# A change to a kernel

A Trainium2 kernel in Tile. Each change is traced through the code before it is run; then its result is given, and at the end why.

## The inputs

From the reference program:

~~~python
D_MODEL = 1024
BATCH = 1
SEQ = 128
DEPTH = 2
DEC_BATCH = 1
DEC_SEQ = 512
PAST_LEN = 128
GRID_W = 64
ROPE_BASE = 10000.0
EPS = 1e-6
Q_BLOCK = 128
H_A = 4
DK_A = 64
DV_A = 128
GATE_RANK = 16
GATE_TAU = 16.0
CHUNK = 64
W_A = H_A * DV_A
H_B = 8
Q_RANK = 384
KV_RANK = 256
NOPE_B = 64
ROPE_B = 32
V_B = 64
QK_B = NOPE_B + ROPE_B
W_B = H_B * V_B
H_C = 4
D_C = 64
W_C = H_C * 2 * D_C
D_FF = 4 * D_MODEL
N_BRANCH = 3
IN_WIDTHS = (H_A * DK_A, H_A * DK_A, W_A, W_A, 2 * GATE_RANK, Q_RANK, KV_RANK, ROPE_B, H_C * 2 * D_C, H_C * 2 * D_C, W_C, N_BRANCH * D_MODEL)
IN_COLS = sum(IN_WIDTHS)
kernel_name = 'hybrid_gla_mla_diff_prefix_dit_step'
~~~

The reference program's inputs, by name, type and shape:

~~~text
x_prompt: float32 [1, 128, 1024]
x_sample: float32 [1, 512, 1024]
state_gla: float32 [1, 2, 2, 4, 64, 128]
cache_mla_ckv: float32 [1, 2, 128, 256]
cache_mla_krope: float32 [1, 2, 128, 32]
cache_diff_k: float32 [1, 2, 128, 4, 2, 64]
cache_diff_v: float32 [1, 2, 128, 4, 128]
c: float32 [1, 1024]
c_ctx: float32 [1024]
w_mod: float32 [2, 1024, 6144]
b_mod: float32 [2, 6144]
g_norm1: float32 [2, 1024]
g_norm2: float32 [2, 1024]
w_in: float32 [2, 1024, 6848]
w_gla_a2: float32 [2, 2, 16, 256]
b_gla_a: float32 [2, 2, 256]
g_gla_out: float32 [2, 128]
g_mla_qa: float32 [2, 384]
g_mla_kva: float32 [2, 256]
w_mla_uq: float32 [2, 384, 768]
w_mla_uk: float32 [2, 256, 512]
w_mla_uv: float32 [2, 256, 512]
g_mla_q: float32 [2, 96]
g_mla_k: float32 [2, 96]
g_diff_q: float32 [2, 64]
g_diff_k: float32 [2, 64]
lam_qk: float32 [2, 4, 64]
g_diff_sub: float32 [2, 128]
w_o_gla: float32 [2, 512, 1024]
w_o_mla: float32 [2, 512, 1024]
w_o_diff: float32 [2, 512, 1024]
w_out: float32 [2, 1024, 1024]
w_mlp1: float32 [2, 1024, 4096]
w_mlp2: float32 [2, 4096, 1024]
~~~

## The kernel

This version passes the check below. Parts that the changes do not touch are left out, as marked.

~~~python
import math
from contextlib import ExitStack, contextmanager
import numpy as np
import concourse.bacc as bacc
import concourse.bass as bass
import concourse.tile as tile
from concourse import mybir
from concourse.bass_utils import run_bass_kernel_spmd
F32 = mybir.dt.float32
F32R = mybir.dt.float32r
I32 = mybir.dt.int32
U8 = mybir.dt.uint8
AF = mybir.ActivationFunctionType
ALU = mybir.AluOpType
AX = mybir.AxisListType
PSUM = bass.MemoryType.PSUM
DRAM = bass.MemoryType.DRAM
D = 1024
DEPTH = 2
NL = 512
NP = 128
T = NL + NP
EPS = 1e-6
GRID_W = 64
HALVES = ((0, 256), (256, 640))
PARTS = (((0, 256, 0),), ((256, 512, 0), (512, 640, 1)))
LEVELS = (64, 32, 16, 8, 4, 2)
VEC = 32
TAGS = {
# ... lines 30 to 35 left out
    "ya": ("gla", 2), "yb": ("yb", 2), "yc": ("dif", 3), "pd0": ("dif", 4), "pd1": ("dif", 2), "gth": ("gth", 3),
    "qdn": ("lat", 5), "kvn": ("lat", 5), "junk": ("lat", 1), "ckvc": ("lat", 1), "latp": ("lat", 2),
    "latq": ("latT", 6), "latk": ("latT", 4),
    "gla_q": ("gla", 1), "gla_k": ("gla", 1), "gla_es": ("gla", 1), "gla_p": ("gla", 10), "gla_v": ("gla", 5),
    "wa2": ("gla", 1), "aT": ("gla", 2), "gla_t0": ("gla", 2), "gla_t1": ("gla", 2),
    "gla_t2": ("gla", 2), "gla_A": ("gla", 2), "gla_o": ("gla", 2),
    **{f"gla_z{h}": ("gla", 1) for h in LEVELS},
    "mla_sq": ("mla", 1), "mla_v": ("mla", 6), "mla_kn": ("mla", 6), "mla_qn": ("mla", 5),
    "mla_pp": ("mla", 1), "mla_qh": ("mla", 2), "mla_ql": ("mla", 2), "mla_kh": ("mla", 2), "mla_kl": ("mla", 2),
    "pt": ("att", 4), "mla_th": ("mla", 2), "mla_tl": ("mla", 2), "mla_tmp": ("mla", 1), "mla_tmp2": ("mla", 1),
    "rt1_32": ("tab", 1), "rt2_32": ("tab", 1), "rt1_64": ("dif", 1), "rt2_64": ("dif", 1),
    "tabdq": ("dif", 1), "tabdk": ("dif", 1), "df_q": ("dif", 5), "df_k": ("dfr", 5), "df_v": ("dif", 10),
    "df_sq": ("dif", 1), "df_qh": ("dif", 2), "df_ql": ("dif", 2), "df_kh": ("dif", 2), "df_kl": ("dif", 2),
    "df_kc": ("dif", 2), "df_vc": ("dif", 2), "df_at": ("dif", 3), "df_pp0": ("dif", 1), "df_pp1": ("dif", 1),
    "df_atp": ("dif", 2), "df_ysq": ("dif", 1), "df_yn": ("dif", 2),
    "yin": ("mrg", 2), "yh": ("mrg", 4), "yl": ("mrg", 4), "th": ("mrg", 2), "mh": ("mo", 8), "ml": ("mo", 8),
    "xin": ("xin", 2), "mjunk": ("mj", 1), "uh": ("mlp", 8), "ul": ("mlp", 8), "relu": ("mlp", 3),
}
PSB = {"pm": {"condb": 1, "g": 4}, "pgla": {"g": 2, "go": 4, "gt": 2}, "patt": {"g": 3, "sc": 2, "y": 1}}
ROW = 448
class Net:
    def __init__(self, nc, tc, a):
        self.nc, self.tc, self.a = nc, tc, a
    def S(self, shape, dt, name):
        pool, bufs = TAGS[name] if name in TAGS else ("small", 2)
        return self.pools[pool].tile(list(shape), dt, name=name, tag=name, bufs=bufs)
    def P(self, shape, name):
        if name == "t":
            name = "g"
        return self.ps.tile(list(shape), F32, name=name, tag=name, bufs=PSB[self.psn][name])
    def load_w(self, src, shape, eng=None):
        nc = self.nc
        raw = self.S(shape, F32, "wraw")
        nc.sync.dma_start(raw, src)
        hi = self.S(shape, F32R, "whi")
        lo = self.S(shape, F32R, "wlo")
        nc.scalar.copy(hi, raw)
        (eng or nc.vector).tensor_tensor(lo, raw, hi.bitcast(F32), op=ALU.subtract)
        return hi, lo
    def mm3(self, out, wh, wl, xh, xl, first, last):
        mm = self.nc.tensor.matmul
        mm(out, wh, xh, start=first, stop=False)
        mm(out, wh, xl, start=False, stop=False)
        mm(out, wl, xh, start=False, stop=last)
    def gemm(self, out, ws, hs, c0, c1):
        n = len(hs)
        for k in range(n):
            (wh, wl), (xh, xl) = ws[k], hs[k]
            self.mm3(out, wh, wl, xh[:, c0:c1], xl[:, c0:c1], k == 0, k == n - 1)
    def gemm_nat(self, out, ws, hs, t0):
        n = len(hs)
        for k in range(n):
            (wh, wl), (xh, xl) = ws[k], hs[k]
            self.mm3(out, xh[:, t0:t0 + 128], xl[:, t0:t0 + 128], wh, wl, k == 0, k == n - 1)
    def rsqrt(self, out, ss, inv_n, n):
        nc = self.nc
        v = self.S([128, n], F32, f"rq_v{n}")
        nc.vector.tensor_scalar(v, ss, inv_n, EPS, op0=ALU.mult, op1=ALU.add)
        t = self.S([128, n], F32, f"rq_t{n}")
        nc.vector.tensor_scalar(t.bitcast(I32), v.bitcast(I32), 1, None, op0=ALU.logical_shift_right)
        nc.vector.tensor_scalar(out.bitcast(I32), t.bitcast(I32), -1.0, float(0x5F3759DF), op0=ALU.mult, op1=ALU.add)
        for _ in range(3):
            nc.vector.tensor_tensor(t, out, out, op=ALU.mult)
            nc.vector.scalar_tensor_tensor(t, t, -0.5, v, op0=ALU.mult, op1=ALU.mult)
            nc.vector.scalar_tensor_tensor(out, t, 1.5, out, op0=ALU.add, op1=ALU.mult)
    def split(self, src, n_free, hi, lo):
        nc = self.nc
        nc.scalar.copy(hi, src)
        nc.vector.tensor_tensor(lo, src, hi.bitcast(F32), op=ALU.subtract)
    def fill(self, n):
        while n > 0 and self.fillq:
            if next(self.fillq[0], self) is self:
                self.fillq.pop(0)
            else:
                n -= 1
    @staticmethod
    def drain(g):
        for _ in g:
            pass
    def consts(self):
        nc, a = self.nc, self.a
        C = lambda shape, name, dt=F32: self.cst.tile(list(shape), dt, name=name)
        self.ident = C([128, 128], "ident")
        nc.sync.dma_start(self.ident, a["ident"])
        self.vec = C([128, DEPTH, VEC], "vec")
        nc.sync.dma_start(self.vec, a["vec"])
        self.bmod = C([128, DEPTH, 48], "bmod")
        nc.sync.dma_start(self.bmod, a["bmod"])
        self.one = C([128, 1], "one")
        nc.vector.memset(self.one, 1.0)
        self.modv = [C([128, 48, 2], f"modv{l}") for l in range(DEPTH)]
        self.moda = [C([128, 48, 2], f"moda{l}") for l in range(DEPTH)]
    def consts2(self):
        nc, a = self.nc, self.a
        C = lambda shape, name, dt=F32: self.cst.tile(list(shape), dt, name=name)
        self.tri = C([128, 128], "tri")
        nc.sync.dma_start(self.tri, a["tri"])
        self.mask = C([128, len(LEVELS), 128], "mask", U8)
        for i in range(len(LEVELS)):
            m = self.S([128, 128], F32, "maskf")
            nc.sync.dma_start(m, a["mask"][:, i])
            nc.vector.tensor_copy(self.mask[:, i], m)
        self.rope = C([128, 4, 192], "rope")
        nc.sync.dma_start(self.rope, a["rope"])
    def cond(self):
        nc = self.nc
        if self.csil is None:
            self.csil = self.cst.tile([128, 16], F32, name="csil")
            nc.sync.dma_start(self.csil, self.a["cond"])
            th = self.S([128, 16], F32, "cth")
            nc.scalar.activation(th, self.csil, AF.Tanh, scale=0.5)
            nc.vector.scalar_tensor_tensor(self.csil, th, 1.0, self.csil, op0=ALU.add, op1=ALU.mult)
            nc.vector.tensor_scalar(self.csil, self.csil, 0.5, None, op0=ALU.mult)
        cb = self.P([128, 16, 128], "condb")
        for j in range(16):
            nc.tensor.matmul(cb[:, j], self.csil[:, j:j + 1].to_broadcast([128, 128]), self.ident)
        self.condb = cb.rearrange("p (s j) n -> p s (j n)", s=2)
    def mod_tile(self, l, i):
        nc = self.nc
        w = self.S([128, 1024], F32, "wraw")
        nc.sync.dma_start(w, self.a["wmod"][l, i])
        for s in range(2):
            junk = self.S([128, 1024], F32, "mjunk")
            nc.vector.tensor_tensor_reduce(
                out=junk, in0=w, in1=self.condb[:, s], scale=1.0, scalar=0.0,
                op0=ALU.mult, op1=ALU.add, accum_out=self.modv[l][:, i, s:s + 1])
        if i % 8 == 7:
            self.mod_fin(l, i // 8)
    def mod_tile_pe(self, i):
        nc = self.nc
        w = self.S([128, 8, 128], F32, "wraw")
        nc.sync.dma_start(w, self.a["wmods"][i])
        p = self.P([128, 512], "g")
        for k in range(8):
            nc.tensor.matmul(p[:, 0:2], w[:, k], self.csil[:, k::8], start=(k == 0), stop=(k == 7))
        nc.scalar.copy(self.modv[0][:, 8 + i], p[:, 0:2])
        if i == 7:
            self.mod_fin(0, 1)
    def mod_fin(self, l, kind):
        nc = self.nc
        sl = slice(kind * 8, kind * 8 + 8)
        nc.vector.tensor_tensor(
            self.moda[l][:, sl], self.modv[l][:, sl],
            self.bmod[:, l, sl].unsqueeze(2).to_broadcast([128, 8, 2]), op=ALU.add)
        if kind in (1, 4):
            g0 = 0 if kind == 1 else 8
            nc.vector.scalar_tensor_tensor(
                self.moda[l][:, sl], self.moda[l][:, sl], 1.0,
                self.vec[:, l, g0:g0 + 8].unsqueeze(2).to_broadcast([128, 8, 2]), op0=ALU.add, op1=ALU.mult)
        if kind == 2:
            nc.vector.tensor_scalar(self.moda[l][:, sl], self.moda[l][:, sl], 0.5, None, op0=ALU.mult)
    def mod_some(self, n):
        for _ in range(n):
            if self.pending:
                self.mod_tile(*self.pending.pop(0))
    def stat_begin(self):
        self.sq = self.S([128, T], F32, "sqacc")
        self.sq_first = {0: True, 1: True}
    def stat_add(self, x, half):
        nc = self.nc
        c0, c1 = HALVES[half]
        if self.sq_first[half]:
            nc.scalar.activation(self.sq[:, c0:c1], x[:, c0:c1], AF.Square)
            self.sq_first[half] = False
            return
        t = self.S([128, 384], F32, "sqt")
        nc.scalar.activation(t[:, :c1 - c0], x[:, c0:c1], AF.Square)
        nc.vector.tensor_tensor(self.sq[:, c0:c1], self.sq[:, c0:c1], t[:, :c1 - c0], op=ALU.add)
    def norm(self, l, which, xs):
        nc = self.nc
        oa, ob = (8, 0) if which == 0 else (32, 24)
        hh = [self.S([128, T], F32R, "hh") for k in range(8)]
        hl = [self.S([128, T], F32R, "hl") for k in range(8)]
        for half, (c0, c1) in enumerate(HALVES):
# ... lines 210 to 218 left out
            for k in range(8):
# ... lines 220 to 227 left out
                nc.scalar.copy(hh[k][:, c0:c1], t[:, :n])
                (nc.gpsimd if k % 2 else nc.vector).tensor_tensor(
                    hl[k][:, c0:c1], t[:, :n], hh[k][:, c0:c1].bitcast(F32), op=ALU.subtract)
        return list(zip(hh, hl))
# ... lines 232 to 249 left out
    def rope_tables(self, which):
        nc = self.nc
        for nm, g0, n, o in which:
            cs = self.S([128, 4, 2, n], F32, f"tab{nm}")
            g = self.row[:, g0:g0 + n]
            nc.gpsimd.tensor_tensor(
                cs[:, :, 0], self.rope[:, :, o:o + n], g.unsqueeze(1).to_broadcast([128, 4, n]), op=ALU.mult)
            q = n // 4
            gs = g.rearrange("p (a b c) -> p a b c", a=2, b=2)
            for tt in range(4):
                sv = self.rope[:, tt, o + n:o + 2 * n].rearrange("p (a b c) -> p a b c", a=2, b=2)
                dv = cs[:, tt, 1].rearrange("p (a b c) -> p a b c", a=2, b=2)
                for b in range(2):
                    nc.gpsimd.tensor_tensor(dv[:, :, b], sv[:, :, b], gs[:, :, 1 - b], op=ALU.mult)
            self.tab[nm] = cs
    def rotate(self, out, x, tab, tt, grp, n, eng):
# ... lines 266 to 278 left out
    def proj_tail(self, l, h):
        nc = self.nc
        w = [self.load_w(self.a["wn2"][l, j], [128, 4, 192]) for j in range(2)]
        ws = [(w[k // 4][0][:, k % 4], w[k // 4][1][:, k % 4]) for k in range(8)]
        self.qdn = [self.S([128, 384], F32, "qdn") for t in range(5)]
        self.krn = self.S([128, 5, 32], F32, "krn")
        self.aan = self.S([128, 5, 33], F32, "aan")
        nc.vector.memset(self.aan[:, :, 32:33], 1.0)
        for tt in range(5):
            p = self.P([128, 512], "g")
            self.gemm_nat(p[:, :192], ws, h, tt * 128)
            nc.scalar.copy(self.qdn[tt][:, 256:384], p[:, 0:128])
            nc.vector.tensor_copy(self.krn[:, tt], p[:, 128:160])
            nc.vector.tensor_copy(self.aan[:, tt, 0:32], p[:, 160:192])
        nc.sync.dma_start(self.a["o_kr"][l], self.krn[:, 4])
    def proj_nat(self, l, idx, h, outs):
        nc = self.nc
        w = [self.load_w(self.a["wn"][l, idx, j], [128, 4, 256]) for j in range(2)]
        ws = [(w[k // 4][0][:, k % 4], w[k // 4][1][:, k % 4]) for k in range(8)]
        for tt in range(5):
            p = self.P([128, 512], "g")
            self.gemm_nat(p[:, :256], ws, h, tt * 128)
            nc.scalar.copy(outs[tt], p[:, :256])
            yield
# ... lines 303 to 336 left out
    def gla_r(self, l, h, js):
        nc = self.nc
        for j in js:
            w = self.load_w(self.a["wfm"][l, 4 + j], [128, 8, 128])
            ws = [(w[0][:, k], w[1][:, k]) for k in range(8)]
            for c0, c1 in HALVES:
                p = self.P([128, 512], "g")
                n = c1 - c0
                self.gemm(p[:, :n], ws, h, c0, c1)
                t = self.S([128, 384], F32, "gth")
                nc.scalar.activation(t[:, :n], p[:, :n], AF.Tanh, scale=0.5)
                nc.vector.scalar_tensor_tensor(t[:, :n], t[:, :n], 1.0, p[:, :n], op0=ALU.add, op1=ALU.mult)
                nc.sync.dma_start(self.yr[:, j, c0:c1], t[:, :n])
                yield
# ... lines 351 to 401 left out
    def gla_chunk(self, l, c):
# ... lines 403 to 406 left out
        A = self.S([128, 4, 128], F32, "gla_A")
        def lv(ap, h):
            return ap.rearrange("p a (n u h) -> p a n u h", u=2, h=h)
        for li, h in enumerate(LEVELS + (1,)):
            n = 64 // h
            dt = self.S([128, 4, 128], F32, "gla_t0")
            mid = lv(pi, h)[:, :, :, 0, h - 1:h].to_broadcast([128, 4, n, h])
            d5, f5 = lv(dt, h), lv(pf, h)
            for hd in range(1):
                nc.gpsimd.tensor_tensor(d5[:, :, :, 1], f5[:, :, :, 1], mid, op=ALU.subtract)
                nc.gpsimd.tensor_tensor(d5[:, :, :, 0], mid, f5[:, :, :, 0], op=ALU.subtract)
            nc.scalar.activation(dt, dt, AF.Exp)
            kt = self.S([128, 4, 128], F32, "gla_t1")
            qt = self.qz[h] if h > 1 else self.S([128, 4, 128], F32, "gla_t2")
            k5, q5 = lv(kt, h), lv(qt, h)
            ki, qi = lv(k, h), lv(q, h)
            for r, u in ((0, 1), (64, 0)):
                rs = slice(r, r + 64)
                nc.vector.tensor_tensor(q5[rs, :, :, u], qi[rs, :, :, u], d5[rs, :, :, u], op=ALU.mult)
                if h == 1:
                    nc.scalar.mul(q5[rs, :, :, 1 - u], qi[rs, :, :, 1 - u], 2.0)
                    nc.gpsimd.memset(k5[rs, :, :, u], 0.0)
                    nc.vector.tensor_copy(k5[rs, :, :, 1 - u], ki[rs, :, :, 1 - u])
            if h > 1:
# ... lines 431 to 434 left out
            if li == 0:
                nc.scalar.copy(A, p)
            else:
                nc.vector.copy_predicated(A, self.mask[:, li - 1].unsqueeze(1).to_broadcast([128, 4, 128]), p)
        if c < 4:
            ei = self.S([128, 4, 128], F32, "gla_t0")
            nc.gpsimd.tensor_tensor(
                ei[64:128], pi[64:128, :, 127:128].to_broadcast([64, 4, 128]), pf[64:128], op=ALU.subtract)
            nc.scalar.activation(ei[64:128], ei[64:128], AF.Exp)
# ... lines 444 to 446 left out
        for hd in range(4):
            nc.tensor.matmul(o[:, hd], A[:, hd], self.v[c][:, hd * 128:hd * 128 + 128], start=True, stop=(c == 4))
            if c < 4:
                nc.tensor.matmul(o[:, hd], ei[:, hd], self.st[c][:, hd], start=False, stop=True)
        sq = self.S([128, 4, 128], F32, "gla_o")
        nc.scalar.activation(sq, o, AF.Square)
# ... lines 453 to 464 left out
        nc.sync.dma_start(self.yd[0][:, :, cs], y)
    def gla_chunks(self, l):
        self.qz = {}
        for h in LEVELS:
            z = self.S([128, 4, 128], F32, f"gla_z{h}")
            zv = z.rearrange("p a (n u h) -> p a n u h", u=2, h=h)
            nc = self.nc
            nc.gpsimd.memset(zv[0:64, :, :, 0], 0.0)
            nc.gpsimd.memset(zv[64:128, :, :, 1], 0.0)
            self.qz[h] = z
        for c in range(5):
            self.gla_chunk(l, c)
            self.fill(3)
    def mla_down(self, l, h):
        nc = self.nc
        self.kvn = [self.S([128, 256], F32, "kvn") for t in range(5)]
        self.drain(self.proj_nat(l, 2, h, self.kvn))
        self.drain(self.proj_nat(l, 3, h, [q[:, 0:256] for q in self.qdn]))
    def mla_latent(self, l):
        nc = self.nc
        ss = self.S([128, 3, 5], F32, "mla_ss")
        for tt in range(5):
            for i, (src, n) in enumerate(((self.qdn[tt], 384), (self.kvn[tt], 256), (self.krn[:, tt], 32))):
                j = self.S([128, 384], F32, "junk")
                nc.scalar.activation(j[:, :n], src, AF.Square, accum_out=ss[:, i, tt:tt + 1])
        self.sskr = self.S([128, 6], F32, "sskr")
        nc.vector.tensor_copy(self.sskr[:, 0:4], ss[:, 2, 0:4])
# ... lines 492 to 501 left out
        for i in range(5):
            isq = i < 3
            src, f = (self.qdn, i) if isq else (self.kvn, i - 3)
            g = self.vec[:, l, (17 if isq else 20) + f:][:, 0:1]
            n = T if isq else T + 128
            hi = self.S([128, n], F32R, "latq" if isq else "latk")
            lo = self.S([128, n], F32R, "latq" if isq else "latk")
            p = self.P([128, 4, 128], "t")
            for tt in range(4):
# ... lines 511 to 524 left out
            if isq:
                self.qdT.append((hi, lo))
            else:
                self.ckvT.append((hi, lo))
                nc.sync.dma_start(self.a["o_ckv"][l, :, f], f32)
        self.krg = self.S([128, 6, 32], F32, "krg")
        krc = self.S([128, 32], F32, "krc")
        nc.sync.dma_start(krc, self.a["krc"][l])
        j = self.S([128, 384], F32, "junk")
        nc.scalar.activation(j[:, :32], krc, AF.Square, accum_out=self.sskr[:, 4:5])
        gk = self.row[:, 160:192]
        for tt in range(4):
            self.rotate(self.krg[:, tt:tt + 1], self.krn[:, tt:tt + 1], "mk", tt, 1, 32, nc.gpsimd)
        nc.gpsimd.tensor_tensor(self.krg[:, 4], krc, gk, op=ALU.mult)
        nc.gpsimd.tensor_tensor(self.krg[:, 5], self.krn[:, 4], gk, op=ALU.mult)
    def mla_keys(self, l, grp):
        nc = self.nc
# ... lines 542 to 549 left out
        rq = self.S([128, 5, 4], F32, "mla_rq")
        self.up[grp] = (qn, kn, rq)
        for kt in range(6):
            p = self.P([128, 512], "g")
# ... lines 554 to 603 left out
    def softmax(self, sc, rq, out, tag):
        nc = self.nc
        nm = self.S([128, 1], F32, f"sm_m")
        ax = AX.XY if len(sc.shape) == 3 else AX.X
        nc.vector.tensor_reduce(out=nm, in_=sc, axis=ax, op=ALU.max, negate=True)
        b = self.S([128, 1], F32, f"sm_b")
        nc.vector.tensor_tensor(b, nm, rq, op=ALU.mult)
        s = self.S([128, 1], F32, f"sm_s{tag}")
        nc.scalar.activation(out, sc, AF.Exp, bias=b, scale=rq, accum_out=s)
        return s
# ... lines 614 to 658 left out
    def mla_values_dot(self, hd, qp, pts, pv):
# ... lines 660 to 662 left out
        for k0 in (0, 2, 4):
# ... lines 664 to 675 left out
            for i in range(nk):
                kt = k0 + i
                vw = self.vv[kt][:, pr, 2 * e:2 * e + 2].rearrange("p a b -> p (a b)")
                nc.tensor.matmul(o, vw, th[:, i * 256:i * 256 + 256], start=(kt == 0), stop=False)
                nc.tensor.matmul(o, vw, tl[:, i * 256:i * 256 + 256], start=False, stop=(kt == 4))
    def mla_prompt(self, grp, hd, stk, pp):
        nc = self.nc
        qh, ql, kh, kl = stk
        sc = self.P([128, 512], "t")
        self.mm3(sc[:, 0:128], qh[:, 512:640], ql[:, 512:640], kh[:, 640:768], kl[:, 640:768], True, True)
        s = self.softmax(sc[:, 0:128], self.up[grp][2][:, 4, hd:hd + 1], pp, 0)
        rs = self.S([128, 1], F32, "sm_r")
        nc.vector.reciprocal(rs, s)
        nc.vector.tensor_scalar(pp, pp, rs, None, op0=ALU.mult)
    def mla_prompt_dot(self, pr, pp, yb):
# ... lines 691 to 699 left out
        for e in range(2):
            vw = self.vv[5][:, pr, 2 * e:2 * e + 2].rearrange("p a b -> p (a b)")
            cs = slice(e * 128, e * 128 + 128)
            nc.tensor.matmul(pv[:, cs], vw, th[:, cs], start=True, stop=False)
            nc.tensor.matmul(pv[:, cs], vw, tl[:, cs], start=False, stop=True)
        for e in range(2):
            main, oth = (0, 64) if e == 0 else (64, 0)
            cs = slice(e * 128, e * 128 + 128)
            tmp = self.S([128, 128], F32, "mla_tmp2")
# ... lines 709 to 711 left out
    def mla_attend(self, l):
# ... lines 713 to 717 left out
        for i, (g, hd, qp) in enumerate(steps):
# ... lines 719 to 725 left out
                pts[i + 1] = self.mla_scores(*n, stk[n[:2]])
            if hd % 2 == 0 and qp == 0:
                yb = self.S([128, T], F32, "yb")
                pp = self.S([128, 2, 128], F32, "mla_pp")
            if qp == 0:
                pv = self.P([128, 512], "y")
                self.mla_prompt(g, hd, stk[g, hd], pp[:, hd % 2])
            self.mla_values_dot(hd, qp, pts.pop(i), pv)
            if g == 0 and hd >= 2:
                for _ in range(4):
                    next(ups, None)
            else:
                self.fill(1)
            if qp == 1:
                main, oth = (0, 64) if hd % 2 == 0 else (64, 0)
                tmp = self.S([128, 512], F32, "mla_tmp")
                nc.scalar.copy(tmp[main:main + 64], pv[oth:oth + 64])
                nc.vector.tensor_tensor(
                    yb[main:main + 64, 0:512], pv[main:main + 64], tmp[main:main + 64], op=ALU.add)
                if hd % 2:
                    self.mla_prompt_dot(hd // 2, pp, yb)
                    nc.sync.dma_start(self.yd[1][:, g * 2 + hd // 2], yb)
                if (g, hd) == (0, 3):
                    self.mla_values(l, 1)
    def diff_proj(self, l, ch, i, h):
        r = [self.S([128, 256], F32, f"df_{'qkv'[i]}") for t in range(5)]
        self.raw[ch, i] = r
        return self.proj_nat(l, 4 + ch * 3 + i, h, r)
    def diff_prep(self, l, ch, i):
        nc = self.nc
        x = self.raw[ch, i]
        tab, g0 = (("dq", 0), ("dk", 64))[i]
        ss = self.S([128, 5, 4], F32, "df_ss")
        for tt in range(5):
            sq = self.S([128, 4, 64], F32, "df_sq")
            x4 = x[tt].rearrange("p (a b) -> p a b", a=4)
            nc.gpsimd.tensor_tensor(sq, x4, x4, op=ALU.mult)
            nc.vector.tensor_reduce(out=ss[:, tt], in_=sq, axis=AX.X, op=ALU.add)
        r = self.S([128, 5, 4], F32, "df_r")
        self.rsqrt(r.rearrange("p b c -> p (b c)"), ss.rearrange("p b c -> p (b c)"), 1.0 / 64, 20)
        for tt in range(5):
            x4 = x[tt].rearrange("p (a b) -> p a b", a=4)
            if tt < 4:
                self.rotate(x4, x4, tab, tt, 4, 64, nc.vector if i == 0 else nc.gpsimd)
            else:
                nc.vector.tensor_tensor(
                    x4, x4, self.row[:, g0:g0 + 64].unsqueeze(1).to_broadcast([128, 4, 64]), op=ALU.mult)
# ... lines 773 to 779 left out
        nc.vector.tensor_scalar(rq, r, 0.125, None, op0=ALU.mult)
        self.rqd[ch] = rq
    def diff_heads(self, q, k, hd, kc):
        nc = self.nc
# ... lines 784 to 800 left out
    def diff_scores(self, hd, qp, stk, rq, s0):
        qh, ql, kh, kl = stk
        As = []
        for qt in (2 * qp, 2 * qp + 1):
            cs = slice(qt * 128, qt * 128 + 128)
            ps_, ss_ = [], []
            for c in range(2):
# ... lines 808 to 812 left out
                pt = self.S([128, T], F32, f"pd{c}")
                ss_.append(self.softmax(sc[:, :, 0:320], rq[:, qt, hd * 2 + c:hd * 2 + c + 1],
                                        pt.rearrange("p (a b) -> p a b", a=2), c))
                ps_.append(pt)
# ... lines 817 to 838 left out
    def diff_prompt(self, hd, stk, rq, s0):
# ... lines 840 to 842 left out
        for c in range(2):
# ... lines 844 to 847 left out
            pt = self.S([128, 128], F32, f"df_pp{c}")
            ss_.append(self.softmax(sc[:, 0:128], rq[:, 4, hd * 2 + c:hd * 2 + c + 1], pt, c))
            pps.append(pt)
        self.diff_mix(pps[0], pps[1], ss_, s0)
        p = self.P([128, 512], "t")
# ... lines 853 to 856 left out
    def diff_next(self, l, h):
        for i in (1, 0):
            yield from self.diff_proj(l, 1, i, h)
            self.diff_prep(l, 1, i)
        yield from self.diff_proj(l, 1, 2, h)
        self.nc.sync.dma_start(self.a["o_dv"][l, :, 256:512], self.raw[1, 2][4])
    def diff_attend(self, l, h):
        nc = self.nc
        steps = [(ch, hd, qp) for ch in range(2) for hd in range(2) for qp in range(2)]
        kcs, vcs, stk, s0, pts = {}, {}, {}, {}, {}
        def load(ch):
            kcs[ch] = self.S([128, 2, 128], F32, "df_kc")
            nc.sync.dma_start(kcs[ch], self.a["kdc"][l, :, ch * 2:ch * 2 + 2])
            vcs[ch] = self.S([128, 256], F32, "df_vc")
            nc.sync.dma_start(vcs[ch], self.a["vdc"][l, :, ch * 256:ch * 256 + 256])
        def head(ch, hd):
            stk[ch, hd] = self.diff_heads(self.raw[ch, 0], self.raw[ch, 1], hd, kcs[ch])
            s0[ch, hd] = self.S([128, 4], F32, "df_s0")
        def scores(ch, hd, qp):
            return self.diff_scores(hd, qp, stk[ch, hd], self.rqd[ch], s0[ch, hd])
        load(0)
        head(0, 0)
        pts[0] = scores(0, 0, 0)
        nxt = self.diff_next(l, h)
        for i, (ch, hd, qp) in enumerate(steps):
            if qp == 0 and i + 2 < len(steps):
                n = steps[i + 2][:2]
                if n == (1, 0):
                    next(nxt)
                    load(1)
                head(*n)
            if i + 1 < len(steps):
                pts[i + 1] = scores(*steps[i + 1])
            v = self.raw[ch, 2]
            if hd == 0 and qp == 0:
                s_p = self.S([128, 2], F32, "df_sp")
                yc = [self.S([128, T], F32, "yc") for _ in range(2)]
                ats = []
            if qp == 0:
                py = self.P([128, 4, 128], "y")
                ats.append(self.diff_prompt(hd, stk[ch, hd], self.rqd[ch], s_p[:, hd:hd + 1]))
            self.diff_dot(hd, qp, pts.pop(i), v[0:4] + [vcs[ch]], py)
            if ch == 0:
                for _ in range(5):
                    next(nxt, None)
            else:
                self.fill(2)
            if qp == 1:
                self.diff_out(l, py, s0[ch, hd], 4, [yc[hd]])
            if hd == 1 and qp == 1:
                yp = self.P([128, 2, 128], "t")
                for e in range(2):
                    nc.tensor.matmul(yp[:, e], ats[e], v[4][:, e * 128:e * 128 + 128])
                self.diff_out(l, yp, s_p, 2, yc)
                for e in range(2):
                    nc.sync.dma_start(self.yd[2][:, ch * 2 + e], yc[e])
    def diff_mix(self, p0, p1, ss_, s0):
        nc = self.nc
        nc.vector.tensor_copy(s0, ss_[0])
        rt = self.S([128, 1], F32, "df_rt")
        nc.vector.reciprocal(rt, ss_[1])
        nc.vector.tensor_scalar(rt, rt, ss_[0], self.nlam, op0=ALU.mult, op1=ALU.mult)
        nc.vector.scalar_tensor_tensor(p0, p1, rt, p0, op0=ALU.mult, op1=ALU.add)
    def diff_out(self, l, py, s0, n, out):
        nc = self.nc
        yn = self.S([128, 4, 128], F32, "df_yn")
        nc.scalar.copy(yn[:, :n], py)
        r0 = self.S([128, n], F32, f"df_r0{n}")
        nc.vector.reciprocal(r0, s0)
        sq = self.S([128, 4, 128], F32, "df_ysq")
        nc.scalar.activation(sq[:, :n], yn[:, :n], AF.Square)
        ss = self.S([128, n], F32, f"df_yss{n}")
        nc.vector.tensor_reduce(out=ss, in_=sq[:, :n], axis=AX.X, op=ALU.add)
        nc.vector.tensor_tensor(ss, ss, r0, op=ALU.mult)
        nc.vector.tensor_tensor(ss, ss, r0, op=ALU.mult)
        r = self.S([128, n], F32, f"df_yr{n}")
        self.rsqrt(r, ss, 1.0 / 128, n)
        nc.vector.tensor_tensor(r, r, r0, op=ALU.mult)
        nc.vector.tensor_tensor(yn[:, :n], yn[:, :n], r.unsqueeze(2).to_broadcast([128, n, 128]), op=ALU.mult)
        p = self.P([128, 512], "t")
        for i in range(n):
            nc.tensor.transpose(p[:, i * 128:i * 128 + 128], yn[:, i], self.ident)
        if n == 4:
            nc.scalar.mul(out[0][:, 0:512], p, self.gsub)
        else:
            for i in range(n):
                nc.scalar.mul(out[i][:, 512:640], p[:, i * 128:i * 128 + 128], self.gsub)
    def gates(self, l, b, m, h):
        w = self.load_w(self.a["wfm"][l, 8 + b * 8 + m], [128, 8, 128])
        ws = [(w[0][:, k], w[1][:, k]) for k in range(8)]
        res = []
        for c0, c1 in HALVES:
            p = self.P([128, 512], "g")
            self.gemm(p[:, :c1 - c0], ws, h, c0, c1)
            res.append(p)
        return res
    def gates_early(self, l, b, h, ms):
        nc = self.nc
        for m in ms:
            self.early.add((b, m))
            w = self.load_w(self.a["wfm"][l, 8 + b * 8 + m], [128, 8, 128])
            ws = [(w[0][:, k], w[1][:, k]) for k in range(8)]
            for c0, c1 in HALVES:
                n = c1 - c0
                p = self.P([128, 512], "g")
                self.gemm(p[:, :n], ws, h, c0, c1)
                t = self.S([128, 384], F32, "gth")
                nc.scalar.activation(t[:, :n], p[:, :n], AF.Tanh, scale=0.5)
                nc.sync.dma_start(self.gd[b][:, m, c0:c1], t[:, :n])
                yield
    def merge(self, l, b, h):
        nc = self.nc
        ys = []
        for j in range(4):
            y = self.S([128, T], F32, "yin")
            nc.sync.dma_start(y, self.yd[b][:, j])
            yh = self.S([128, T], F32R, "yh")
            yl = self.S([128, T], F32R, "yl")
            self.split(y, T, yh, yl)
            ys.append((yh, yl))
        outs = []
        if b == 0:
            self.mg = [self.S([128, T], F32, "x") for m in range(8)]
        mg = self.mg
        for m in range(8):
            if m % 2 == 0:
                wo = self.load_w(self.a["wo"][l, b, m // 2], [128, 2, 4, 128])
            ws = [(wo[0][:, m % 2, k], wo[1][:, m % 2, k]) for k in range(4)]
            t = mg[m] if b == 0 else self.S([128, T], F32, "th")
            if (b, m) in self.early:
                nc.sync.dma_start(t, self.gd[b][:, m])
            else:
                for p, (c0, c1) in zip(self.gates(l, b, m, h), HALVES):
                    nc.scalar.activation(t[:, c0:c1], p[:, :c1 - c0], AF.Tanh, scale=0.5)
            if b == 2:
                mh = self.S([128, T], F32R, "mh")
                ml = self.S([128, T], F32R, "ml")
                outs.append((mh, ml))
            for i, (c0, c1) in enumerate(HALVES):
                n = c1 - c0
                p = self.P([128, 512], "g")
                self.gemm(p[:, :n], ws, ys, c0, c1)
                nc.vector.scalar_tensor_tensor(t[:, c0:c1], t[:, c0:c1], 1.0, p[:, :n], op0=ALU.add, op1=ALU.mult)
                if b:
                    nc.gpsimd.tensor_tensor(mg[m][:, c0:c1], mg[m][:, c0:c1], t[:, c0:c1], op=ALU.add)
                if b == 2:
                    self.split(mg[m][:, c0:c1], n, mh[:, c0:c1], ml[:, c0:c1])
            self.mod_some(1)
        return outs
    def add_res(self, l, kind, m, half, p, src, dst):
        c0 = HALVES[half][0]
        for p0, p1, s in PARTS[half]:
            self.nc.vector.scalar_tensor_tensor(
                dst[:, p0:p1], p[:, p0 - c0:p1 - c0], self.moda[l][:, kind * 8 + m, s:s + 1], src[:, p0:p1],
                op0=ALU.mult, op1=ALU.add)
    def order(self, skew):
        out = [(m, i) for m in range(8 - skew) for i in range(2)]
        out += [(m, 0) for m in range(8 - skew, 8)] + [(m, 1) for m in range(8 - skew, 8)]
        return out
    def out_proj(self, l, ms, xsrc):
        self.stat_begin()
        xs = [self.S([128, T], F32, "x") for k in range(8)]
        wts, xin = {}, {}
        for m, i in self.order(2):
            if m not in wts:
                w = self.load_w(self.a["wout"][l, m], [128, 8, 128])
                wts[m] = [(w[0][:, k], w[1][:, k]) for k in range(8)]
                xin[m] = self.S([128, T], F32, "xin")
                self.nc.sync.dma_start(xin[m], xsrc(m))
            c0, c1 = HALVES[i]
            p = self.P([128, 512], "g")
            self.gemm(p[:, :c1 - c0], wts[m], ms, c0, c1)
            self.add_res(l, 2, m, i, p, xin[m], xs[m])
            self.stat_add(xs[m], i)
        return xs
    def mlp(self, l, xs, h, last):
        nc = self.nc
        for j in range(4):
            hid = []
            for i in range(8):
                w = self.load_w(self.a["w1"][l, j * 8 + i], [128, 8, 128])
                ws = [(w[0][:, k], w[1][:, k]) for k in range(8)]
                uh = self.S([128, T], F32R, "uh")
                ul = self.S([128, T], F32R, "ul")
                for c0, c1 in HALVES:
                    n = c1 - c0
                    p = self.P([128, 512], "g")
                    self.gemm(p[:, :n], ws, h, c0, c1)
                    r = self.S([128, 384], F32, "relu")
                    nc.scalar.activation(r[:, :n], p[:, :n], AF.Relu)
                    nc.scalar.activation(uh[:, c0:c1], r[:, :n], AF.Square)
                    nc.gpsimd.tensor_tensor(r[:, :n], r[:, :n], r[:, :n], op=ALU.mult)
                    nc.vector.tensor_tensor(ul[:, c0:c1], r[:, :n], uh[:, c0:c1].bitcast(F32), op=ALU.subtract)
                hid.append((uh, ul))
                self.mod_some(1)
            wts = {}
            if j == 3 and not last:
                self.stat_begin()
            for m, i in self.order(2 if j == 3 else 0):
                if m not in wts:
                    w = self.load_w(self.a["w2"][l, j, m], [128, 8, 128])
                    wts[m] = [(w[0][:, k], w[1][:, k]) for k in range(8)]
                c0, c1 = HALVES[i]
                p = self.P([128, 512], "g")
                self.gemm(p[:, :c1 - c0], wts[m], hid, c0, c1)
                self.add_res(l, 5, m, i, p, xs[m], xs[m])
                if j == 3 and not last:
                    self.stat_add(xs[m], i)
                if j == 3:
                    dst = self.a["o_x"][:, m] if last else self.xs_dram[:, m]
                    nc.sync.dma_start(dst[:, c0:c1], xs[m][:, c0:c1])
    @contextmanager
    def pool(self, *names, side=None, space=None):
        with ExitStack() as st:
            kw = {} if space is None else {"space": space}
            for n in names:
                p = st.enter_context(self.tc.tile_pool(name=n, bufs=1, side=side, reuse_waits="tile", **kw))
                self.pools[n] = p
            yield p
    def psum(self, name):
        st = ExitStack()
        self.ps = st.enter_context(self.pool(name, space=PSUM))
        self.psn = name
        return st
    def run(self):
        nc, tc, a = self.nc, self.tc, self.a
        self.pools, self.csil = {}, None
        with ExitStack() as top:
            op = top.enter_context
            self.cst = op(tc.tile_pool(name="cst", bufs=1))
            dr = op(tc.tile_pool(name="dr", bufs=1, space=DRAM))
            op(self.pool("small", "tab", "w", "h"))
            self.xs_dram = dr.tile([128, 8, T], F32, name="xs_dram")
            self.gd = [dr.tile([128, 8, T], F32, name=f"gd{b}") for b in range(2)]
            self.yr = dr.tile([128, 4, T], F32, name="yr")
            self.yd = [dr.tile([128, 4, T], F32, name=f"yd{b}") for b in range(3)]
            self.consts()
            xp, nx = ExitStack(), ExitStack()
            xp.enter_context(self.pool("x"))
            nx.enter_context(self.pool("nrm", "mj"))
            pm = self.psum("pm")
            self.cond()
            for i in range(8):
                self.mod_tile(0, i)
                self.mod_tile_pe(i)
            xs = [self.S([128, T], F32, "x") for k in range(8)]
# ... lines 1103 to 1108 left out
            for l in range(DEPTH):
                h = self.norm(l, 0, xs)
                for st in (nx, xp, pm):
                    st.close()
                xs, xp, nx, pm = self.layer(l, h)
            for st in (nx, xp, pm):
                st.close()
    def layer(self, l, h):
        nc, tc, a = self.nc, self.tc, self.a
        self.tables(l)
        self.ghalf = self.S([128, 1], F32, "ghalf")
        nc.vector.tensor_scalar(self.ghalf, self.vec[:, l, 16:17], 0.5, None, op0=ALU.mult)
        self.gsub = self.S([128, 1], F32, "gsub")
        nc.vector.tensor_scalar(self.gsub, self.vec[:, l, 24:25], 1.0 - self.lam_init, None, op0=ALU.mult)
        self.gqk = self.S([96, 1], F32, "gqk")
        nc.vector.tensor_tensor(self.gqk, self.vec[0:96, l, 22:23], self.vec[0:96, l, 23:24], op=ALU.mult)
        self.fillq, self.early, self.up, self.raw, self.rqd = [], set(), {}, {}, {}
        fl, lat, latT, mla = ExitStack(), ExitStack(), ExitStack(), ExitStack()
        fl.enter_context(self.pool("gth", side="right"))
        lat.enter_context(self.pool("lat", side="right"))
        latT.enter_context(self.pool("latT"))
        ps = self.psum("patt")
        self.fillq.append(self.gla_r(l, h, range(4)))
        self.fillq.append(self.gates_early(l, 0, h, range(8)))
        self.fillq.append(self.gates_early(l, 1, h, range(8)))
        self.proj_tail(l, h)
        self.mla_down(l, h)
        self.fill(4)
        self.mla_latent(l)
        lat.close()
        mla.enter_context(self.pool("yb", "att", "mla"))
        self.fill(1)
        self.drain(self.mla_keys(l, 0))
        self.fill(1)
        self.mla_values(l, 0)
        self.fill(2)
        self.mla_attend(l)
        for st in (mla, latT, ps):
            st.close()
        dfr, gla, dif = ExitStack(), ExitStack(), ExitStack()
        dfr.enter_context(self.pool("dfr", side="right"))
        gla.enter_context(self.pool("gla"))
        ps = self.psum("pgla")
        self.gla_gates(l)
# ... lines 1153 to 1157 left out
        self.gla_state(l)
        self.fill(2)
        self.gla_chunks(l)
        self.drain(self.diff_proj(l, 0, 1, h))
        for st in (gla, ps):
            st.close()
        dif.enter_context(self.pool("dif"))
        ps = self.psum("patt")
        self.rope_tables((("dq", 0, 64, 0), ("dk", 64, 64, 0)))
        self.drain(self.diff_proj(l, 0, 0, h))
        self.diff_prep(l, 0, 1)
        self.diff_prep(l, 0, 0)
        self.drain(self.diff_proj(l, 0, 2, h))
        nc.sync.dma_start(self.a["o_dv"][l, :, 0:256], self.raw[0, 2][4])
        self.fill(2)
        self.diff_attend(l, h)
        for st in (dif, ps, dfr):
            st.close()
        for g in self.fillq:
            g.close()
        fl.close()
        pm = self.psum("pm")
        xp, mo, mj, nrm, xin, mrg = (ExitStack() for _ in range(6))
        self.pending = [(l, i) for i in range(16, 48)]
        if l + 1 < DEPTH:
            self.pending += [(l + 1, i) for i in range(16)]
        mj.enter_context(self.pool("mj", side="right"))
        xp.enter_context(self.pool("x"))
        mo.enter_context(self.pool("mo"))
        mrg.enter_context(self.pool("mrg"))
        self.cond()
        self.merge(l, 0, h)
        self.merge(l, 1, h)
        ms = self.merge(l, 2, h)
        mrg.close()
        nrm.enter_context(self.pool("nrm"))
        xin.enter_context(self.pool("xin"))
        xs = self.out_proj(l, ms, (lambda m: a["x"][:, m]) if l == 0 else (lambda m: self.xs_dram[:, m]))
        xin.close()
        h = self.norm(l, 1, xs)
        for st in (nrm, mo):
            st.close()
        nx = ExitStack()
        nx.enter_context(self.pool("nrm"))
        with self.pool("mlp"):
            self.mlp(l, xs, h, l + 1 == DEPTH)
        mj.close()
        return xs, xp, nx, pm
def _rope_tables():
    t = np.arange(NL)
    row, col = (t // GRID_W).astype(np.float32), (t % GRID_W).astype(np.float32)
    def tab(dim):
        nf = dim // 4
        inv = (np.float32(10000.0) ** (-np.arange(nf, dtype=np.float32) / np.float32(nf))).astype(np.float32)
        c, s = [], []
        for pos in (row, col):
            ang = (pos[:, None] * inv[None, :]).astype(np.float32)
            co, si = np.cos(ang).astype(np.float32), np.sin(ang).astype(np.float32)
            c += [co, co]
            s += [-si, si]
        return np.concatenate(c, 1), np.concatenate(s, 1)
    cd, sd = tab(64)
    cm, sm = tab(32)
    full = np.concatenate([cd, sd, cm, sm], 1)
    return np.ascontiguousarray(full.reshape(4, 128, 192).transpose(1, 0, 2))
def _level_masks():
    s, t = np.arange(128)[:, None], np.arange(128)[None, :]
    out = []
    for h in LEVELS[1:] + (1,):
        same = (s // (2 * h)) == (t // (2 * h))
        out.append(same if h == 1 else same & ((s // h) != (t // h)))
    return np.ascontiguousarray(np.stack(out, 1).astype(np.float32))
def _ktile(w, n):
    *b, k, m = w.shape
    return np.moveaxis(w.reshape(*b, k // 128, 128, m), -3, -2)
def _cols(w, n):
    *b, k, m = w.shape
    t = w.reshape(*b, k // 128, 128, m // n, n)
    nb = len(b)
    return np.ascontiguousarray(t.transpose(*range(nb), nb + 2, nb + 1, nb, nb + 3))
def _layout(i):
# ... lines 1239 to 1253 left out
    for c in range(2):
        for o in (2240, 2752, 3264):
            ch.append(w[:, :, o + c * 256:o + c * 256 + 256])
    ch = np.stack(ch, 1)
    d["wn"] = np.ascontiguousarray(ch.reshape(DEPTH, 10, 2, 4, 128, 256).transpose(0, 1, 2, 4, 3, 5))
# ... lines 1259 to 1292 left out
    st = g["state_gla"][0]
    d["state"] = np.ascontiguousarray(st.transpose(0, 1, 3, 2, 4).reshape(DEPTH, 128, 4, 128))
    d["ckvc"] = np.ascontiguousarray(g["cache_mla_ckv"][0].transpose(0, 2, 1).reshape(DEPTH, 2, 128, 128).transpose(0, 2, 1, 3))
    d["krc"] = np.ascontiguousarray(g["cache_mla_krope"][0])
    kd = g["cache_diff_k"][0].reshape(DEPTH, 128, 4, 128)
    d["kdc"] = np.ascontiguousarray(kd.transpose(0, 3, 2, 1))
    d["vdc"] = np.ascontiguousarray(g["cache_diff_v"][0].reshape(DEPTH, 128, 512))
    d["ident"] = np.eye(128, dtype=f)
    d["tri"] = np.triu(np.full((128, 128), 1.0 / 16.0, f))
    d["mask"] = _level_masks()
    d["rope"] = _rope_tables()
    return d
TCKW = {}
_OUTS = {
    "o_x": (128, 8, T), "o_st": (DEPTH, 128, 4, 128), "o_ckv": (DEPTH, 128, 2, 128),
    "o_kr": (DEPTH, 128, 32), "o_dk": (DEPTH, 128, 512), "o_dv": (DEPTH, 128, 512),
}
def _build(nc, tc, a):
    Net(nc, tc, a).run()
def _unlayout(r):
    x = r["o_x"].transpose(1, 0, 2).reshape(D, T).T
    st = r["o_st"].reshape(DEPTH, 2, 64, 4, 128).transpose(0, 1, 3, 2, 4)[None]
    ckv = r["o_ckv"].transpose(0, 3, 2, 1).reshape(1, DEPTH, 128, 256)
    return (
        np.ascontiguousarray(x[NL:])[None], np.ascontiguousarray(x[:NL])[None], np.ascontiguousarray(st),
        np.ascontiguousarray(ckv), r["o_kr"][None], r["o_dk"].reshape(1, DEPTH, 128, 4, 2, 64),
        r["o_dv"].reshape(1, DEPTH, 128, 4, 128))
def kernel(**inputs):
    d = _layout(inputs)
    nc = bacc.Bacc("TRN2", target_bir_lowering=False, num_devices=1)
    a = {}
    for k, v in d.items():
        a[k] = nc.dram_tensor(k, v.shape, mybir.dt.from_np(v.dtype), kind="ExternalInput").ap()
    for k, s in _OUTS.items():
        a[k] = nc.dram_tensor(k, s, F32, kind="ExternalOutput").ap()
    with tile.TileContext(nc) as tc:
        _build(nc, tc, a)
    r = run_bass_kernel_spmd(nc, [d], core_ids=[0]).results[0]
    return _unlayout(r)
~~~

## The check

Each version is built for the chip and then run in the instruction-level simulator with its race detector on. The run must end, and the outputs must be finite and agree with the reference within bounds. A version can fail by a data race, a semaphore race, a deadlock, NaN or inf, wrong values, a read of memory that it has not written, or a refusal by the build. The simulator fills memory that was never written with NaN and refuses most reads of bytes that still belong to an earlier tile. Tile gives a tile its slot at its first write; tiles of one tag take their slots in the order in which the code first writes them, while other ready work may be reordered; a deadlock over slots is found when the kernel is built. The race detector takes semaphore waits and drains, with what follows from them, as order. Queue order serves between TensorE's matmuls and transposes, except in the row-tile case below; on another engine it does not order a compute instruction's write after an earlier compute instruction's read, whatever the distance. It also counts as data races, when nothing orders them, two engines on one PSUM bank and 32-partition quadrant, reads included; two matmuls from different row tiles of one tiling mode into one bank and quadrant; and two Pool instructions in which different Q7 cores both read or both write the same 16 partitions, the cores being counted from each operand's start partition. A wait on an engine's compute instruction covers its earlier compute instructions. Most reads of SBUF or PSUM bytes last written under another tensor's name are refused, padding included.

## Change 1, to the kernel above

~~~diff
--- before.py
+++ after.py
@@ -474,7 +474,7 @@
             self.qz[h] = z
         for c in range(5):
             self.gla_chunk(l, c)
-            self.fill(3)
+            self.fill(FG)
     def mla_down(self, l, h):
         nc = self.nc
         self.kvn = [self.S([128, 256], F32, "kvn") for t in range(5)]
@@ -735,7 +735,7 @@
                 for _ in range(4):
                     next(ups, None)
             else:
-                self.fill(1)
+                self.fill(FM)
             if qp == 1:
                 main, oth = (0, 64) if hd % 2 == 0 else (64, 0)
                 tmp = self.S([128, 512], F32, "mla_tmp")
@@ -900,7 +900,7 @@
                 for _ in range(5):
                     next(nxt, None)
             else:
-                self.fill(2)
+                self.fill(FD)
             if qp == 1:
                 self.diff_out(l, py, s0[ch, hd], 4, [yc[hd]])
             if hd == 1 and qp == 1:
@@ -1087,7 +1087,7 @@
             dr = op(tc.tile_pool(name="dr", bufs=1, space=DRAM))
             op(self.pool("small", "tab", "w", "h"))
             self.xs_dram = dr.tile([128, 8, T], F32, name="xs_dram")
-            self.gd = [dr.tile([128, 8, T], F32, name=f"gd{b}") for b in range(2)]
+            self.gd = [dr.tile([128, 8, T], F32, name=f"gd{b}") for b in range(3)]
             self.yr = dr.tile([128, 4, T], F32, name="yr")
             self.yd = [dr.tile([128, 4, T], F32, name=f"yd{b}") for b in range(3)]
             self.consts()
@@ -1131,6 +1131,7 @@
         self.fillq.append(self.gla_r(l, h, range(4)))
         self.fillq.append(self.gates_early(l, 0, h, range(8)))
         self.fillq.append(self.gates_early(l, 1, h, range(8)))
+        self.fillq.append(self.gates_early(l, 2, h, range(8)))
         self.proj_tail(l, h)
         self.mla_down(l, h)
         self.fill(4)
@@ -1171,10 +1172,11 @@
         nc.sync.dma_start(self.a["o_dv"][l, :, 0:256], self.raw[0, 2][4])
         self.fill(2)
         self.diff_attend(l, h)
+        self.fill(FE)
+        for g in self.fillq:
+            g.close()
         for st in (dif, ps, dfr):
             st.close()
-        for g in self.fillq:
-            g.close()
         fl.close()
         pm = self.psum("pm")
         xp, mo, mj, nrm, xin, mrg = (ExitStack() for _ in range(6))
@@ -1302,6 +1304,7 @@
     d["mask"] = _level_masks()
     d["rope"] = _rope_tables()
     return d
+FM, FG, FD, FE = 1, 3, 2, 0
 TCKW = {}
 _OUTS = {
     "o_x": (128, 8, T), "o_st": (DEPTH, 128, 4, 128), "o_ckv": (DEPTH, 128, 2, 128),
~~~

### Trace

1. The diff, hunk by hunk.
- `gla_chunks`: `fill(3)` becomes `fill(FG)`, FG = 3.
- `mla_attend`: `fill(1)` becomes `fill(FM)`, FM = 1.
- `diff_attend`: `fill(2)` becomes `fill(FD)`, FD = 2.
- `run`: `self.gd` grows from two to three DRAM tiles [128, 8, 640]; new name `gd2`.
- `layer`: a fourth generator, `gates_early(l, 2, h, range(8))`, joins `fillq`. It touches tags `wraw`, `whi`, `wlo`, PSUM `g`, `gth`, the set `early`, and `gd[2]`.
- `layer`: `fill(FE)` with FE = 0 is added; `g.close()` moves ahead of the pool closes.
- Module level: the four constants are defined.

2. The constants equal the old literals. They are globals bound at import, before `kernel` runs. `fill(0)` fails `while n > 0` and emits nothing. `g.close()` on a generator stopped at `yield` emits no instruction, since neither generator has a `finally`. No instruction or wait moves.

3. Operands of the new generator. The weight is `wfm[l, 8 + b*8 + m]`, index 24 + m, at most 31. `gates(l, 2, m, h)` in `merge` reads the same index. `gd2` is written by `nc.sync.dma_start(self.gd[b][:, m, c0:c1], t[:, :n])`, SBUF to DRAM, fp32 to fp32, with no cast. The growth is 128·8·640·4 = 2,621,440 bytes of DRAM. SBUF and PSUM tags gain allocations but no slots.

4. Who writes `gd2` before it is read? `merge` has `if (b, m) in self.early: nc.sync.dma_start(t, self.gd[b][:, m])`, which reads all 640 columns. `gates_early` runs `self.early.add((b, m))` before half 0 and yields after each half. If the queue stops after half 0, (2, m) is marked while columns 256:640 were never written. The question is therefore the parity of the yields taken from the fourth generator.

5. Counting rule. `fill` lowers n only on a real yield; an exhausted generator is popped at no cost. The generators give 8 (`gla_r`), 16, 16 and 16 yields. All are even, so the parity is that of the total N of fill counts, and the fourth generator receives N − 40.

6. Printed fills per layer.
- Before `mla_attend`: 4 + 1 + 1 + 2 = 8.
- `mla_attend`: the `steps` line is left out. The printed uses (`(g, hd) == (0, 3)`, `g * 2 + hd // 2` into four `yd` columns, qp 0 and 1) give 2·4·2 = 16 steps. The four with `g == 0 and hd >= 2` advance `ups`. The other 12 call `fill(1)`, so the total is 20.
- After `gla_state`: 2, total 22.
- `gla_chunks`: 5·3 = 15, total 37.
- Before `diff_attend`: 2, total 39.
- `diff_attend`: four steps with ch == 1, `fill(2)` each, 8, total 47.

7. The count 47 exceeds the old supply of 40. The old queue simply ran dry, with every `gd0` and `gd1` gate complete, so parity never mattered there. Lines 1153 to 1157 of `layer` and parts of the gla and mla functions are left out and may hold further fills; they are not counted.

8. The fourth generator, run with N = 47. Yield 40 finishes b = 1, m = 7, as the first unit of the `fill(2)` before `diff_attend`. Its second unit pops that generator and takes yield 41: (2, 0) half 0.
- Step i = 4: (2,0) half 1, (2,1) half 0.
- Step i = 5: (2,1) half 1, (2,2) half 0.
- Step i = 6: (2,2) half 1, (2,3) half 0.
- Step i = 7: (2,3) half 1, then... this would be yield 49, which disagrees with 47.

9. Correction. The total is 37 before that `fill(2)` and 39 after it, so yields 38 and 39 still belong to b = 1.
- i = 4: yield 40 (b = 1 done), yield 41 = (2,0) half 0.
- i = 5: (2,0) half 1, (2,1) half 0.
- i = 6: (2,1) half 1, (2,2) half 0.
- i = 7: yield 46 = (2,2) half 1, yield 47 = (2,3) half 0.
Seven yields are taken. `early` holds (2,0) to (2,3). `fill(FE)` adds none, and `g.close()` ends the generator. `gd2[:, 3, 256:640]` has no writer.

10. The read. In `merge(0, 2, h)` at m = 3 the test is true, and the DMA loads `gd2[:, 3]`, 640 columns, into `th`. 384 columns per partition were never written under any instruction of layer 0. The `scalar_tensor_tensor` on `t[:, 256:640]` then carries them into `mg[3]`, `mh`, `ml` and `out_proj`.

11. Remaining places. Slots: each added unit in `diff_attend` allocates one `g` tile (3 slots) and one `gth` tile, and both have all their readers inside the unit, so neither is held across the yield. The weight tiles are held across one yield; with ch == 1 `nxt` was advanced 21 times against 15 yields and is finished, so no other `load_w` comes between. The `gth` pool stays open until `fl.close()`. Ordering of the `gd2` writes before the reads is a tile dependency that Tile tracks.

12. Weighing. The build should succeed: no new slots, legal operands, no held tile that closes a cycle. On the printed count the first fault, the same on every schedule, is the DMA read of unwritten `gd2[:, 3, 256:640]` in layer 0. The read of unwritten memory comes first; NaN in `o_x` follows from it and would be the report if the DRAM read is let through. An odd number of unseen fills would make the count even and let it pass. The forecast is a failure at that read.

Verdict before the run: it reads memory that it has not written, or goes out of bounds (chance of passing: 36 in 100).

### Result

The version produced NaN or inf.

~~~text
NonfiniteError: gd2_75 has 49152 nan elements, 60%
~~~

## Trying a fix

Step 10 found this fault. The message's 49152 is 128 · 384, and 60% is 384 of 640 columns: one `gd2` plane whose second half was never written. The repair tried here puts (b, m) in `early` only once both halves are written, whatever the fill count.

~~~diff
--- before.py
+++ after.py
@@ -954,5 +954,4 @@
         nc = self.nc
         for m in ms:
-            self.early.add((b, m))
             w = self.load_w(self.a["wfm"][l, 8 + b * 8 + m], [128, 8, 128])
             ws = [(w[0][:, k], w[1][:, k]) for k in range(8)]
@@ -964,4 +963,6 @@
                 nc.scalar.activation(t[:, :n], p[:, :n], AF.Tanh, scale=0.5)
                 nc.sync.dma_start(self.gd[b][:, m, c0:c1], t[:, :n])
+                if c1 == T:
+                    self.early.add((b, m))
                 yield
     def merge(self, l, b, h):
~~~

A generator closed after half 0 now leaves its gate out of `early`, so `merge` recomputes both halves through `gates`, as branch 2 did before the change. Complete gates are still loaded from `gd2`. The half written early stays unread, which is harmless. No slot or allocation before `merge` moves. The remaining risk is a slot or ordering fault later in `merge` where loaded and recomputed gates mix, and it looks small. Chance of passing: 93 in 100.

The patched version passed the check.

The run passes with a gate marked in `early` only after its second half is stored. It confirms the cause, but not the printed count of 47 units. The patched version was not run on a chip. The patch cures the fault. It gives up a half gate already stored, which `merge` computes again. Keeping track of halves, so that `merge` loads a stored half, would also do.

## Why change 1 failed

`merge` takes membership in `early` to mean that all of `self.gd[b][:, m]` is written. The rule comes from the code: a mark that stands for several writes may be read only if all of them have been issued, and the generator can be closed at any `yield`. A mark set before the last write is safe only if the generator is sure to reach that write, or the mark is taken back.

Before the change the queue ran out before the close on the printed count, so every marked gate was complete.

A chip would be harmed too (not run): the code would use unwritten DRAM bytes as gate values for 384 tokens.

The trace in hindsight. Step 4 found the cause; steps 9 and 10 followed it to the load. Step 8 is false: "Yield 40 finishes b = 1, m = 7, as the first unit of the `fill(2)`". On the printed count those units are yields 38 and 39, as step 9 corrected. Step 12 placed the NaN report "in `o_x`"; the message names `gd2`. Step 12 and the verdict also named the wrong kind of failure: the unwritten columns were reported as NaN in `gd2`, not as a refused read of unwritten memory. Steps 6, 7 and 9 rested on the left-out `steps` line and on uncounted fills. The result settles that the total is odd in the layer that failed, but not that it is 47, that m = 3 or that the layer is 0. It also settles that the build succeeded, as step 11 argued. The trace named no second fault, and the patched version showed none.

To carry over. When work is added to a queue of generators that are advanced a fixed number of times and then closed, count advances against yields. Check that any "done" mark set before the last write cannot be left standing when the generator stops partway.
